# Expert weight streaming on the sync queue: transfers, semaphores and host layout regrouped into pairs of units

A Trainium2 kernel in raw Bass, reviewed for correctness before it was run.

## The reference

~~~python
import math
import jax, jax.numpy as jnp
from jax import lax
import numpy as np
D_MODEL = 1024
BATCH = 1
SEQ = 256
DEPTH = 1
N_META = 16
CONV_CH = D_MODEL
CONV_WIDTH = 31
RET_HEADS = 4
RET_DK = 256
RET_DV = 512
RET_CHUNK = 128
ROPE_BASE = 10000.0
COLS_CONV = 2 * CONV_CH
COLS_Q = RET_HEADS * RET_DK
COLS_K = RET_HEADS * RET_DK
COLS_V = RET_HEADS * RET_DV
COLS_G = RET_HEADS * RET_DV
COLS_GATE = 2 * D_MODEL
PROJ_COLS = COLS_CONV + COLS_Q + COLS_K + COLS_V + COLS_G + COLS_GATE
N_EXPERTS = 32
TOP_K = 4
D_EXPERT = D_MODEL
SWIGLU_LIMIT = 7.0
SWIGLU_ALPHA = 1.702
EXPERT_BLOCK = 128
EPS = 1e-5
kernel_name = "hybrid_conv_retention_moe_block"
def rmsnorm(x, w):
    x32 = x.astype(jnp.float32)
    y = x32 * lax.rsqrt(jnp.mean(x32 * x32, axis=-1, keepdims=True) + EPS)
    return (y * w.astype(jnp.float32)).astype(x.dtype)
def layernorm(x, w, b):
    x32 = x.astype(jnp.float32)
    mu = jnp.mean(x32, axis=-1, keepdims=True)
    xc = x32 - mu
    y = xc * lax.rsqrt(jnp.mean(xc * xc, axis=-1, keepdims=True) + EPS)
    return (y * w.astype(jnp.float32) + b.astype(jnp.float32)).astype(x.dtype)
def rotary(x, positions):
    d = x.shape[-1]
    inv_freq = ROPE_BASE ** (-jnp.arange(0, d, 2, dtype=jnp.float32) / d)
    ang = positions.astype(jnp.float32)[:, None] * inv_freq[None, :]
    cos = jnp.cos(ang)[None, :, None, :]
    sin = jnp.sin(ang)[None, :, None, :]
    x32 = x.astype(jnp.float32)
    x1, x2 = x32[..., : d // 2], x32[..., d // 2:]
    return jnp.concatenate([x1 * cos - x2 * sin, x2 * cos + x1 * sin], axis=-1)
def causal_depthwise_conv(u, w, b):
    out = lax.conv_general_dilated(
        u, w[:, None, :].astype(u.dtype), window_strides=(1,),
        padding=[(CONV_WIDTH - 1, 0)],
        dimension_numbers=("NWC", "WIO", "NWC"),
        feature_group_count=u.shape[-1])
    return out + b
def chunkwise_retention(q, k, v):
    Bsz, L, H, _ = q.shape
    C = RET_CHUNK
    pad = C - N_META
    padf = lambda t: jnp.pad(t.astype(jnp.float32), ((0, 0), (pad, 0), (0, 0), (0, 0)))
    q, k, v = padf(q), padf(k), padf(v)
    Lp = L + pad
    nC = Lp // C
    q = q.reshape(Bsz, nC, C, H, RET_DK)
    k = k.reshape(Bsz, nC, C, H, RET_DK)
    v = v.reshape(Bsz, nC, C, H, RET_DV)
    log_gamma = jnp.log1p(-jnp.exp2(-5.0 - jnp.arange(H, dtype=jnp.float32)))
    idx = jnp.arange(C, dtype=jnp.float32)
    diff = idx[:, None] - idx[None, :]
    decay_in = jnp.where(diff[None] >= 0,
                         jnp.exp(log_gamma[:, None, None] * jnp.maximum(diff, 0.0)[None]), 0.0)
    zeta = jnp.exp(log_gamma[None, :] * (C - 1 - idx)[:, None])
    xi = jnp.exp(log_gamma[None, :] * (idx + 1.0)[:, None])
    chunk_decay = jnp.exp(log_gamma * C)
    scores = jnp.einsum("bnihd,bnjhd->bnhij", q, k) * decay_in[None, None]
    inner = jnp.einsum("bnhij,bnjhe->bnihe", scores, v)
    kz = k * zeta[None, None, :, :, None]
    def step(R, inp):
        qc, kc, vc = inp
        cross = jnp.einsum("bihd,bhde->bihe", qc, R)
        R = R * chunk_decay[None, :, None, None] + jnp.einsum("bjhd,bjhe->bhde", kc, vc)
        return R, cross
    R0 = jnp.zeros((Bsz, H, RET_DK, RET_DV), jnp.float32)
    _, cross = lax.scan(step, R0, (q.transpose(1, 0, 2, 3, 4),
                                   kz.transpose(1, 0, 2, 3, 4),
                                   v.transpose(1, 0, 2, 3, 4)))
    cross = cross.transpose(1, 0, 2, 3, 4) * xi[None, None, :, :, None]
    y = (inner + cross).reshape(Bsz, Lp, H, RET_DV)
    return y[:, pad:]
def token_mixer(h, w_in, dw_w, dw_b, ln_w, ln_b, w_conv_out, b_conv_out, gn_w, w_ret_out, w_mix_out):
    Bsz, L, _ = h.shape
    z = h @ w_in
    splits = np.cumsum([COLS_CONV, COLS_Q, COLS_K, COLS_V, COLS_G]).tolist()
    z_conv, z_q, z_k, z_v, z_g, z_gate = jnp.split(z, splits, axis=-1)
    a, b = jnp.split(z_conv, 2, axis=-1)
    u = a * jax.nn.sigmoid(b)
    u = causal_depthwise_conv(u, dw_w, dw_b)
    u = jax.nn.silu(layernorm(u, ln_w, ln_b))
    y_conv = u @ w_conv_out + b_conv_out
    pos = jnp.arange(L)
    q = rotary(z_q.reshape(Bsz, L, RET_HEADS, RET_DK), pos) * (RET_DK ** -0.5)
    k = rotary(z_k.reshape(Bsz, L, RET_HEADS, RET_DK), pos)
    v = z_v.reshape(Bsz, L, RET_HEADS, RET_DV)
    y = chunkwise_retention(q, k, v)
    mu = jnp.mean(y, axis=-1, keepdims=True)
    yc = y - mu
    y = yc * lax.rsqrt(jnp.mean(yc * yc, axis=-1, keepdims=True) + EPS)
    y = y.reshape(Bsz, L, RET_HEADS * RET_DV) * gn_w.astype(jnp.float32)
    y_ret = (jax.nn.silu(z_g.astype(jnp.float32)) * y).astype(h.dtype) @ w_ret_out
    g_a, g_b = jnp.split(z_gate, 2, axis=-1)
    merged = jax.nn.sigmoid(g_a) * y_conv + jax.nn.sigmoid(g_b) * y_ret
    return merged @ w_mix_out
def moe_ffn(xn, w_router, b_router, w_gate_up, b_gate_up, w_down, b_down):
    Bsz, L, D = xn.shape
    T = Bsz * L
    xt = xn.reshape(T, D)
    logits = (xt @ w_router + b_router).astype(jnp.float32)
    top_v, top_i = lax.top_k(logits, TOP_K)
    gates = jax.nn.softmax(top_v, axis=-1)
    A = T * TOP_K
    e_flat = top_i.reshape(A)
    tok_flat = jnp.arange(A, dtype=jnp.int32) // TOP_K
    w_flat = gates.reshape(A)
    order = jnp.argsort(e_flat)
    e_sorted = e_flat[order]
    counts = jnp.bincount(e_flat, length=N_EXPERTS)
    starts = jnp.cumsum(counts) - counts
    pcounts = (counts + EXPERT_BLOCK - 1) // EXPERT_BLOCK * EXPERT_BLOCK
    pends = jnp.cumsum(pcounts)
    pstarts = pends - pcounts
    dest = pstarts[e_sorted] + (jnp.arange(A) - starts[e_sorted])
    n_blocks = -(-A // EXPERT_BLOCK) + N_EXPERTS
    P = n_blocks * EXPERT_BLOCK
    row_tok = jnp.full((P,), T, jnp.int32).at[dest].set(tok_flat[order])
    row_w = jnp.zeros((P,), jnp.float32).at[dest].set(w_flat[order])
    block_e = jnp.minimum(jnp.searchsorted(pends, jnp.arange(n_blocks) * EXPERT_BLOCK, side="right"),
                          N_EXPERTS - 1)
    x_pad = jnp.concatenate([xt, jnp.zeros((1, D), xt.dtype)], axis=0)
    xs = x_pad[row_tok].reshape(n_blocks, EXPERT_BLOCK, D)
    def expert_block(args):
        xb, e = args
        hgu = xb @ w_gate_up[e] + b_gate_up[e]
        h_gate, h_up = jnp.split(hgu, 2, axis=-1)
        h_gate = jnp.minimum(h_gate, SWIGLU_LIMIT)
        h_up = jnp.clip(h_up, -SWIGLU_LIMIT, SWIGLU_LIMIT)
        act = h_gate * jax.nn.sigmoid(SWIGLU_ALPHA * h_gate) * (h_up + 1.0)
        return act @ w_down[e] + b_down[e]
    ys = lax.map(expert_block, (xs, block_e)).reshape(P, D)
    out = jax.ops.segment_sum(ys * row_w[:, None], row_tok, num_segments=T + 1)[:T]
    return out.reshape(Bsz, L, D).astype(xn.dtype)
def setup_inputs(seed: int = 0) -> dict:
    key = jax.random.key(seed)
    ks = jax.random.split(key, 24)
    f32 = jnp.float32
    nrm = lambda k, shape, scale: jax.random.normal(k, shape, f32) * scale
    gain = lambda k, shape: 1.0 + 0.02 * jax.random.normal(k, shape, f32)
    return {
        "x": jax.random.normal(ks[0], (BATCH, SEQ, D_MODEL), f32),
        "meta_tokens": nrm(ks[1], (N_META, D_MODEL), 1.0),
        "norm_mix_w": gain(ks[2], (DEPTH, D_MODEL)),
        "w_in": nrm(ks[3], (DEPTH, D_MODEL, PROJ_COLS), D_MODEL ** -0.5),
        "conv_dw_w": nrm(ks[4], (DEPTH, CONV_WIDTH, CONV_CH), CONV_WIDTH ** -0.5),
        "conv_dw_b": nrm(ks[5], (DEPTH, CONV_CH), 0.02),
        "conv_ln_w": gain(ks[6], (DEPTH, CONV_CH)),
        "conv_ln_b": nrm(ks[7], (DEPTH, CONV_CH), 0.02),
        "w_conv_out": nrm(ks[8], (DEPTH, CONV_CH, D_MODEL), CONV_CH ** -0.5),
        "b_conv_out": nrm(ks[9], (DEPTH, D_MODEL), 0.02),
        "ret_gn_w": gain(ks[10], (DEPTH, RET_HEADS * RET_DV)),
        "w_ret_out": nrm(ks[11], (DEPTH, RET_HEADS * RET_DV, D_MODEL), (RET_HEADS * RET_DV) ** -0.5),
        "w_mix_out": nrm(ks[12], (DEPTH, D_MODEL, D_MODEL), D_MODEL ** -0.5),
        "norm_ffn_w": gain(ks[13], (DEPTH, D_MODEL)),
        "w_router": nrm(ks[14], (DEPTH, D_MODEL, N_EXPERTS), D_MODEL ** -0.5),
        "b_router": nrm(ks[15], (DEPTH, N_EXPERTS), 0.01),
        "w_gate_up": nrm(ks[16], (DEPTH, N_EXPERTS, D_MODEL, 2 * D_EXPERT), D_MODEL ** -0.5),
        "b_gate_up": nrm(ks[17], (DEPTH, N_EXPERTS, 2 * D_EXPERT), 0.02),
        "w_down": nrm(ks[18], (DEPTH, N_EXPERTS, D_EXPERT, D_MODEL), D_EXPERT ** -0.5),
        "b_down": nrm(ks[19], (DEPTH, N_EXPERTS, D_MODEL), 0.02),
        "norm_final_w": gain(ks[20], (D_MODEL,)),
    }
def reference(x, meta_tokens, norm_mix_w, w_in, conv_dw_w, conv_dw_b, conv_ln_w, conv_ln_b,
              w_conv_out, b_conv_out, ret_gn_w, w_ret_out, w_mix_out, norm_ffn_w,
              w_router, b_router, w_gate_up, b_gate_up, w_down, b_down, norm_final_w):
    Bsz = x.shape[0]
    meta = jnp.broadcast_to(meta_tokens[None].astype(x.dtype), (Bsz, N_META, x.shape[-1]))
    h = jnp.concatenate([meta, x], axis=1)
    for layer in range(DEPTH):
        h = h + token_mixer(rmsnorm(h, norm_mix_w[layer]), w_in[layer], conv_dw_w[layer],
                            conv_dw_b[layer], conv_ln_w[layer], conv_ln_b[layer],
                            w_conv_out[layer], b_conv_out[layer], ret_gn_w[layer],
                            w_ret_out[layer], w_mix_out[layer])
        h = h + moe_ffn(rmsnorm(h, norm_ffn_w[layer]), w_router[layer], b_router[layer],
                        w_gate_up[layer], b_gate_up[layer], w_down[layer], b_down[layer])
    out = rmsnorm(h, norm_final_w)
    return out[:, N_META:]
_drawn_inputs = setup_inputs
def setup_inputs(seed=0):
    import zlib
    import numpy as np
    out = dict(_drawn_inputs(seed))
    spreads = {}
    factors = {'b_gate_up': 5.497, 'b_down': 6.367, 'norm_final_w': 2.958}
    for name, (base, spread) in spreads.items():
        noise = np.random.default_rng([zlib.crc32(name.encode()), seed]).standard_normal(out[name].shape)
        drawn = base * np.exp(spread * noise) if base else spread * noise
        out[name] = __import__('jax').numpy.asarray(drawn.astype(out[name].dtype))
    for name, factor in factors.items():
        out[name] = (out[name] * factor).astype(out[name].dtype)
    return out
~~~

## The kernel before

This version passed the check below.

Parts that the change does not touch are left out, as marked.

~~~python
from contextlib import ExitStack
import concourse.bass as bass
from concourse import mybir
F32 = mybir.dt.float32
I32 = mybir.dt.int32
U32 = mybir.dt.uint32
R32 = mybir.dt.float32r
BF16 = mybir.dt.bfloat16
ALU = mybir.AluOpType
ACT = mybir.ActivationFunctionType
AX_X = mybir.AxisListType.X
P = 128
D = 1024
KC = D // P
META = 16
REAL = 256
TT = REAL // P
TALL = META + REAL
TAPS = 31
PADL = TAPS - 1 - META
HEADS = 4
DK = 256
DV = 512
VC = DV // P
UNIT = 256
HID = 512
NE = 32
TOPK = 4
SLOTS = 64
MAXB = 48
LOADS = 12
AHEAD = 4
HW = KC * UNIT // 2
HS = 4
PARTS = 3
EPS = 1e-5
LIMIT = 7.0
ALPHA = 1.702
TAP0, LNW, LNB, BCO, GNW = 0, 256, 264, 272, 280
NPAR = 296
# ... lines 41 to 54 left out
def build_block(nc, a, out):
    with ExitStack() as ctx:
        def sb(name, shape, dt=F32):
            return ctx.enter_context(nc.sbuf_tensor(name, shape, dt))
        def sem(name):
            return ctx.enter_context(nc.semaphore(name))
        pb = ctx.enter_context(nc.psum_tensor("pb", [P, 8, 512], F32))
# ... lines 62 to 68 left out
        scratch = sb("scratch", [P, 11296])
        split_w = sb("split_w", [P, 2 * HS * HW])
        whi = nc.alloc_sbuf_tensor_at("whi", [P, HS, HW], R32, offset=nc.sbuf_base - 8 * HS * HW)
        wlo = nc.alloc_sbuf_tensor_at("wlo", [P, HS, HW], R32, offset=nc.sbuf_base - 4 * HS * HW)
# ... lines 73 to 97 left out
        def pair_of(rows, n):
            views = [parts[0:rows, pair_at[0] + c * n:pair_at[0] + (c + 1) * n] for c in range(2)]
            pair_at[0] += 2 * n
            return views
        nhi, nlo = (v.rearrange("p (k n) -> p k n", k=KC) for v in pair_of(P, KC * TALL))
        gslot = stat[:, 21:22]
# ... lines 104 to 106 left out
        hotT = ubuf[:, 1536:1536 + REAL]
        flat = scratch[:, :]
        at = [0]
        def tmp(*shape):
            n = 1
            for s in shape:
                n *= s
            v = flat[:, at[0]:at[0] + n]
            at[0] += n
            assert at[0] <= 11296
            if len(shape) == 2:
                v = v.rearrange("p (a b) -> p a b", a=shape[0])
            return v
        decay = tmp(HEADS, TALL)
        cos = tmp(TALL)
# ... lines 122 to 134 left out
        sigb = tmp(2, TALL)
        dflat = flat[:, early:]
        hm = dflat[:, 0:D]
        xn = dflat[:, D:4 * D].rearrange("p (a b) -> p a b", a=3)
        wmb = dflat[:, 4 * D:5 * D]
        prow = dflat[:, 5 * D:5 * D + 384].rearrange("p (a b) -> p a b", a=3)
        junk1 = dflat[:, 5 * D + 384:6 * D + 384]
        sq = flat[:, 0:KC * REAL].rearrange("p (a b) -> p a b", a=KC)
        sga = flat[:, 4096:4096 + KC * REAL].rearrange("p (a b) -> p a b", a=KC)
        sgb = flat[:, 6144:6144 + KC * REAL].rearrange("p (a b) -> p a b", a=KC)
        rflat = rT[:, :, :].rearrange("p a b -> p (a b)")
        lnd = flat[:, KC * REAL:(KC + 1) * REAL].rearrange("p (t n) -> p t n", t=TT)
        brows = rflat[0:3 * NE, 0:3 * D]
        gatehot = flat[:, 0:TT * SLOTS].rearrange("p (a b) -> p a b", a=TT)
        hg = flat[0:SLOTS, 256:256 + HID]
        hu = flat[0:SLOTS, 768:768 + HID]
        sig = flat[0:SLOTS, 1280:1280 + HID]
        gates = flat[:, 1792:1792 + REAL]
        pick = flat[:, 2048:3072]
        act = pick[0:SLOTS, :].rearrange("p (s n) -> p s n", s=2)
        at[0] = 3072
        wr = tmp(KC, NE)
        brb, nblk, pend = tmp(NE), tmp(NE), tmp(NE)
        lg, mask, gdense, slot = (tmp(TT, NE) for _ in range(4))
        top, topf, gate4 = tmp(TT, 8), tmp(TT, TOPK), tmp(TT, TOPK)
        assert at[0] <= 4096
        xres = ring[:, 5, :, :].rearrange("p a b -> p (a b)").rearrange("p (a b) -> p a b", a=TT)
        x3 = flat[:, 8192:8192 + PARTS * TT * D // 2].bitcast(BF16).rearrange("p (q a b) -> p q a b", q=PARTS, a=TT)
        junk2 = rflat[:, 4096:5120]
        xn2 = yret[:, :, :].rearrange("p a b -> p (a b)").rearrange("p (a b) -> p a b", a=TT)
        xn2T = ring[:, 4, :, :]
        osb = rflat[:, KC * REAL:2 * KC * REAL].rearrange("p (a b) -> p a b", a=TT)
        nwb = cv[:, :, :].rearrange("p a b -> p (a b)").rearrange("p (a b) -> p a b", a=2)
        x_in, meta_in, wmb_in = sem("x_in"), sem("meta_in"), sem("wmb_in")
        eid_in, par_in, bias_in, tab_in, rout_in, nwb_in = (sem(n) for n in ("eid_in", "par_in", "bias_in", "tab_in", "rout_in", "nwb_in"))
        landed = [sem(f"landed{s}") for s in range(6)]
        e_in = [sem(f"e_in{s}") for s in range(LOADS)]
        e_first = [sem(f"e_first{s}") for s in range(AHEAD)]
        consts = sem("consts")
        masked = sem("masked")
        cols = sem("cols")
        colse = sem("colse")
        a_full, b_full = sem("a_full"), sem("b_full")
        a_free, b_free = sem("a_free"), sem("b_free")
        sq_done, vr_done, pow_done, xn_done = (sem(n) for n in ("sq_done", "vr_done", "pow_done", "xn_done"))
        sig_done = sem("sig_done")
        conv_step = sem("conv_step")
        nlo_done = sem("nlo_done")
        m_hi, m_lo = sem("m_hi"), sem("m_lo")
        m_used = sem("m_used")
        rope_done, rope_step = sem("rope_done"), sem("rope_step")
        vt_done, v_done = sem("vt_done"), sem("v_done")
        sc_done, s_done, y_done = sem("sc_done"), sem("s_done"), sem("y_done")
        gn_step, gv_done, gp_done, yn_done = sem("gn_step"), sem("gv_done"), sem("gp_done"), sem("yn_done")
        yt_done, rt_done = sem("yt_done"), sem("rt_done")
        sum1, sum2, sum3 = sem("sum1"), sem("sum2"), sem("sum3")
        xc_done, lsq_done, lnv_done, lnp_done, lnd_done, lnx_done, ln_done = (
            sem(n) for n in ("xc_done", "lsq_done", "lnv_done", "lnp_done", "lnd_done", "lnx_done", "ln_done"))
        gb_done, merged = sem("gb_done"), sem("merged")
# ... lines 194 to 196 left out
        rank_step = sem("rank_step")
        w_used = sem("w_used")
        lgt_read = sem("lgt_read")
        hid_done = sem("hid_done")
# ... lines 201 to 211 left out
        w_ro = a["w_ret_out"][0].rearrange("(k p) n -> p k n", p=P)
        w_mo = a["w_mix_out"][0].rearrange("(k p) n -> p k n", p=P)
        w_gu, w_dn = a["w_gate_up"], a["w_down"]
        def expert_src(e, of, i):
            if isinstance(e, int):
                return of[e, i, :, :]
            return of[bass.ds(e, 1), i, :, :].rearrange("o p n -> p (o n)")
        UC = D // UNIT
        U_A, U_B = 0, UC
        U_Q, U_K, U_V, U_G, U_GA, U_GB = 2 * UC, 3 * UC, 4 * UC, 6 * UC, 8 * UC, 9 * UC
        GATE0 = 2 * UC + 6 * HEADS
        RET0, CONV0 = GATE0 + 2 * UC, GATE0 + 3 * UC
        LRET, LCONV, LMIX = RET0, RET0 + 2 * UC, RET0 + 3 * UC
        def place(u):
            s = (u + 4) % 6
            return s, sum(1 for v in range(u + 1) if (v + 4) % 6 == s)
        def bank_sems(f):
            return (b_full, b_free) if f % 2 else (a_full, a_free)
        def m_raw(u, c):
            s = place(u)[0]
            return ring[:, s, :, :].rearrange("p a b -> p (a b)")[:, c * HW:(c + 1) * HW]
        def first_place(n):
            return split_w[:, n * 2 * D:(n + 1) * 2 * D]
        def place_at(n):
            if n < 2:
                return pair_w[:, n * 2 * D:(n + 1) * 2 * D]
            if n < 4:
                return rflat[:, (n - 2) * 2 * D:(n - 1) * 2 * D]
            if n in (6, 7):
                return flat[:, 4096 + (n - 6) * 2 * D:4096 + (n - 5) * 2 * D]
            return ring[:, n - 4 if n < 6 else n - 6, :, :].rearrange("p a b -> p (a b)")
        block = ctx.enter_context(nc.Block())
        @block.sync
        def _(sp):
            def load(u, src, col):
                s = place(u)[0]
                if u >= 6:
                    before_ = u - 6
                    if before_ < RET0:
                        sp.wait_ge(m_lo, 2 * before_ + 2)
                    elif before_ < LMIX:
                        f = RET0 + (before_ - LRET) // 2 if before_ < LCONV else CONV0 + before_ - LCONV
                        sp.wait_ge(bank_sems(f)[0], 2 * (f // 2) + 2)
                sp.dma_start(ring[:, s, :, :], src[:, :, col * UNIT:col * UNIT + UNIT]).then_inc(landed[s], 16)
            def first_unit(n):
                sp.dma_start(first_place(n), expert_src(0, w_gu, n)).then_inc(e_first[n], 16)
            def unit(n, e, of, i):
                sp.dma_start(place_at(n), expert_src(e, of, i)).then_inc(e_in[n], 16)
            xr = a["x"][0].rearrange("(t p) n -> p t n", p=P)
            sp.dma_start(hm[0:META, :], a["meta_tokens"]).then_inc(meta_in, 16)
            sp.dma_start(hx[:, 0, :], xr[:, 0, :]).then_inc(x_in, 16)
            sp.dma_start(wmb, a["norm_mix_w"][0:1, :].to_broadcast([P, D])).then_inc(wmb_in, 16)
            sp.dma_start(hx[:, 1, :], xr[:, 1, :]).then_inc(x_in, 16)
            for i in range(UC):
                load(2 * i, w_in, U_B + i)
                load(2 * i + 1, w_in, U_A + i)
            for h in range(HEADS):
                u = 2 * UC + 6 * h
                load(u, w_in, U_Q + h)
                load(u + 1, w_in, U_K + h)
                for c in range(2):
                    load(u + 2 + c, w_in, U_V + 2 * h + c)
                for c in range(2):
                    load(u + 4 + c, w_in, U_G + 2 * h + c)
            for g in range(UC):
                load(GATE0 + 2 * g, w_in, U_GA + g)
                load(GATE0 + 2 * g + 1, w_in, U_GB + g)
            for r in range(UC):
                if r == 3:
                    sp.wait_ge(a_full, RET0)
                    sp.wait_ge(b_full, RET0)
                    for n in range(AHEAD):
                        first_unit(n)
                    unit(0, 0, w_gu, 4)
                    unit(1, 0, w_gu, 5)
                load(LRET + 2 * r, w_ro[:, 0:KC, :], r)
                load(LRET + 2 * r + 1, w_ro[:, KC:2 * KC, :], r)
            for i in range(UC):
                load(LCONV + i, w_co, i)
            for n in range(UC):
                if n == 2:
                    sp.wait_ge(a_full, CONV0)
                    sp.wait_ge(b_full, CONV0)
                    unit(2, 0, w_gu, 6)
                    unit(3, 0, w_gu, 7)
                load(LMIX + n, w_mo, n)
            sp.wait_ge(a_full, 48)
            sp.wait_ge(b_full, 48)
            sp.dma_start(wr, a["w_router"][0].rearrange("(k p) n -> p k n", p=P)).then_inc(rout_in, 16)
            sp.dma_start(brb, a["b_router"][0:1, :].to_broadcast([P, NE])).then_inc(rout_in, 16)
            sp.dma_start(nwb[:, 0, :], a["norm_ffn_w"][0:1, :].to_broadcast([P, D])).then_inc(nwb_in, 16)
            sp.dma_start(nwb[:, 1, :], a["norm_final_w"].rearrange("(o n) -> o n", o=1)[0:1, :]
                         .to_broadcast([P, D])).then_inc(nwb_in, 16)
            unit(4, 0, w_dn, 0)
            unit(5, 0, w_dn, 1)
            sp.wait_ge(merged, KC)
            unit(6, 1, w_gu, 0)
            unit(7, 1, w_gu, 1)
            sp.wait_ge(a_full, 49)
            unit(8, 1, w_gu, 2)
            sp.wait_ge(a_full, 50)
            unit(9, 1, w_gu, 3)
            sp.wait_ge(b_full, 50)
            sp.wait_ge(lgt, 2)
            unit(10, 0, w_dn, 2)
            sp.wait_ge(x3_rdy, TT + PARTS - 1)
            unit(11, 0, w_dn, 3)
            sp.wait_ge(table_done, 4)
            rounds = sp.value_load(nblocks[0:1, 0:1], min_val=NE - 2, max_val=MAXB - 3)
            last = sp.value_load(nblocks[0:1, 1:2], min_val=NE - 1, max_val=MAXB - 2)
            def reload(b, n, e, of, j):
                sp.wait_ge(w_used, LOADS * b + (n + AHEAD + 1))
                unit(n, e, of, j)
            with sp.Fori(0, rounds) as b:
                e0 = sp.value_load(table[0:1, bass.ds(b + 2, 1)], min_val=0, max_val=NE - 1)
                e1 = sp.value_load(table[0:1, bass.ds(b + 3, 1)], min_val=0, max_val=NE - 1)
                for n in range(4):
                    reload(b, n, e0, w_gu, 4 + n)
                for n in range(4, 6):
                    reload(b, n, e0, w_dn, n - 4)
                for n in range(6, 10):
                    reload(b, n, e1, w_gu, n - 6)
                for n in range(10, 12):
                    reload(b, n, e0, w_dn, n - 8)
            el = sp.value_load(table[0:1, bass.ds(last + 1, 1)], min_val=0, max_val=NE - 1)
            for n in range(4):
                reload(rounds, n, el, w_gu, 4 + n)
            for n in range(4, 8):
                reload(rounds, n, el, w_dn, n - 4)
            outr = out[0].rearrange("(t p) n -> p t n", p=P)
            for t in range(TT):
                sp.wait_ge(out_rdy, t + 1)
                sp.dma_start(outr[:, t, :], osb[:, t, :]).then_inc(out_in, 16)
            sp.wait_ge(out_in, 16 * TT)
        @block.gpsimd
        def _(pool):
            pool.memset(ident[:, :], 0.0).then_inc(consts, 1)
            pool.memset(ones[:, :], 1.0).then_inc(consts, 1)
            pool.memset(before[:, :], 1.0).then_inc(consts, 1)
            pool.memset(mhalf[:, :], -0.5).then_inc(consts, 1)
            pool.wait_ge(consts, 3)
            pool.affine_select(out=ident[:, :], in_=ident[:, :], compare_op=ALU.not_equal, fill=1.0,
                               base=0, pattern=[[-1, P]], channel_multiplier=1).then_inc(masked, 1)
            pool.affine_select(out=before[:, :], in_=before[:, :], compare_op=ALU.is_gt, fill=0.0,
                               base=0, pattern=[[1, P]], channel_multiplier=-1).then_inc(masked, 1)
            pool.iota(iota_s[:, :], [[1, SLOTS]], base=1, channel_multiplier=0,
                      allow_small_or_imprecise_dtypes=True).then_inc(consts, 1)
            pool.iota(iota_e[:, :], [[1, NE]], base=0, channel_multiplier=0,
                      allow_small_or_imprecise_dtypes=True).then_inc(consts, 1)
            pool.iota(iota_b[:, :], [[1, MAXB]], base=0, channel_multiplier=0,
# ... lines 362 to 366 left out
            def rsqrt(o, v, n):
                return pool.tensor_tensor(o, v, mhalf[0:v.shape[0], 0:1].to_broadcast([v.shape[0], n]), ALU.pow)
            pool.wait_ge(consts, 4)
            for t in range(3):
                rows = META if t == 2 else P
                pool.wait_ge(vr_done, t + 1)
                rsqrt(stat[0:rows, 6 + t:7 + t], stat[0:rows, 3 + t:4 + t], 1).then_inc(pow_done, 1)
# ... lines 374 to 385 left out
        def _(pe):
            def copyT(o, i, n):
                return pe.transpose(o, i, ident[0:n, 0:n])
            pe.wait_ge(masked, 2)
            pe.wait_ge(par_in, 16 * 7)
            for r, n in enumerate((P, P, NPAR - 2 * P)):
                copyT(pb[:, 0, r * P:r * P + n], prow[0:n, r, :], n).then_inc(cols, 1)
            for t in (0, 1, 2):
                pe.wait_ge(xn_done, t + 1)
                n = META if t == 2 else P
                for k in range(KC):
                    o = pb[:, 1, k * META:(k + 1) * META] if t == 2 else pb[:, 4 + 2 * t + k // 4, (k % 4) * P:(k % 4 + 1) * P]
                    ins = copyT(o, xn[0:n, t, k * P:(k + 1) * P], n)
                ins.then_inc(cols, 1)
            pe.wait_ge(nlo_done, 3)
            def project(u, f, rhs):
# ... lines 402 to 405 left out
                for j in range(2):
                    for k in range(KC):
                        ins = pe.matmul(pb[:, 2 * (f % 2) + j, 0:REAL], ring[:, s, k, j * P:(j + 1) * P], rhs[:, k, :],
                                        start=(k == 0), stop=(k == KC - 1))
                    ins.then_inc(full, 1)
            def split_project(n, odd, fill, bank, t0, free, full):
                pe.wait_ge(free, 2 * fill)
                for c in range(2):
                    pe.wait_ge(m_lo, n + c)
                    x = 2 * odd + c
                    for j in range(2):
                        for k in range(KC // 2):
                            wh, wl = (w[:, x, k * UNIT + j * P:k * UNIT + (j + 1) * P] for w in (whi, wlo))
                            first, last = c == 0 and k == 0, c == 1 and k == KC // 2 - 1
                            kc = c * KC // 2 + k
                            o, xh, xl = pb[:, bank + j, 0:TALL - t0], nhi[:, kc, t0:TALL], nlo[:, kc, t0:TALL]
                            pe.matmul(o, wh, xh, start=first, stop=False)
                            pe.matmul(o, wh, xl, start=False, stop=False)
                            ins = pe.matmul(o, wl, xh, start=False, stop=last)
# ... lines 425 to 428 left out
            with pe.Fori(0, 4) as i:
                split_project(4 * i + 1, 0, i + 1, 0, 0, a_free, a_full)
                split_project(4 * i + 3, 1, i + 1, 2, 0, b_free, b_full)
            def turn_y(h1):
# ... lines 433 to 438 left out
            with pe.Fori(0, HEADS) as h:
                split_project(12 * h + 17, 0, 3 * h + 5, 0, META, a_free, a_full)
                split_project(12 * h + 19, 1, 3 * h + 5, 2, 0, b_free, b_full)
                split_project(12 * h + 21, 0, 3 * h + 6, 0, 0, a_free, a_full)
# ... lines 443 to 474 left out
            for g in range(UC):
                split_project(2 * GATE0 + 4 * g + 1, 0, g + 17, 0, META, a_free, a_full)
                split_project(2 * GATE0 + 4 * g + 3, 1, g + 17, 2, META, b_free, b_full)
                if g == 0:
# ... lines 479 to 484 left out
            for r in range(UC):
# ... lines 486 to 491 left out
                for j in range(2):
                    for k in range(2 * KC):
                        s = place(LRET + 2 * r + k // KC)[0]
                        ins = pe.matmul(pb[:, 2 * (f % 2) + j, 0:REAL], ring[:, s, k % KC, j * P:(j + 1) * P],
                                        rT[:, VC + k, :], start=(k == 0), stop=(k == 2 * KC - 1))
                    ins.then_inc(full, 1)
# ... lines 498 to 512 left out
            for n in range(UC):
                s, use = place(LMIX + n)
                pe.wait_ge(landed[s], 16 * use)
                for t in range(TT):
                    for k in range(KC):
                        ins = pe.matmul(pb[:, n, t * UNIT:(t + 1) * UNIT], yret[:, k, t * P:(t + 1) * P],
                                        ring[:, s, k, :], start=(k == 0), stop=(k == KC - 1))
                ins.then_inc((a_full, b_full)[n // 2], 1)
            for t in range(TT):
                pe.wait_ge(xn_done, 4 + t)
# ... lines 523 to 526 left out
            for t in range(TT):
                pe.wait_ge(x2e, t + 1)
                for k in range(KC):
                    ins = pe.matmul(pb[:, 4 + t, 0:NE], xn2T[:, k, t * P:(t + 1) * P], wr[:, k, :],
                                    start=(k == 0), stop=(k == KC - 1))
                ins.then_inc(lgt, 1)
            pe.wait_ge(route, 2)
            pe.wait_ge(lgt_read, 2)
            pe.matmul(pb[:, 6, 0:NE], before[:, :], mask[:, 0, :], start=True, stop=True).then_inc(rank_step, 1)
            pe.matmul(pb[:, 6, NE:2 * NE], before[:, :], mask[:, 1, :], start=True, stop=False).then_inc(rank_step, 1)
            pe.matmul(pb[:, 6, NE:2 * NE], ones[:, :], mask[:, 0, :], start=False, stop=True).then_inc(rank_step, 1)
            pe.matmul(pb[:, 6, 2 * NE:3 * NE], ones[:, :], mask[:, 0, :], start=True, stop=False).then_inc(rank_step, 1)
            pe.matmul(pb[:, 6, 2 * NE:3 * NE], ones[:, :], mask[:, 1, :], start=False, stop=True).then_inc(rank_done, 1)
            def gather():
                for k in range(KC):
                    for n in range(PARTS * TT):
                        ins = pe.matmul(pb[:, 7, k * SLOTS:(k + 1) * SLOTS], x3[:, n % PARTS, n // PARTS, k * P:(k + 1) * P],
                                        onehot[:, n // PARTS, :], start=(n == 0), stop=(n == PARTS * TT - 1))
                ins.then_inc(gathered, 1)
            def unit_of(n, turn):
                if turn is None:
                    pe.wait_ge(e_first[n], 16)
                    w = first_place(n)
                else:
                    pe.wait_ge(e_in[n], 16 * turn + 16)
                    w = place_at(n)
                return w.rearrange("p (k n) -> p k n", k=2)
            def hidden(s, n0, turn, n=None):
                bank = 4 + s
                if n is not None:
                    pe.wait_ge(min_rdy, n)
                    pe.wait_ge(clip_rdy, n)
                for u in range(2):
                    pe.matmul(pb[u * SLOTS:(u + 1) * SLOTS, bank, :], pick_e[:, :],
                              bias3[:, u * D + s * HID:u * D + (s + 1) * HID],
                              start=True, stop=False, skip_group_check=True)
                for i in range(4):
                    w = unit_of(n0 + i, turn)
                    for k in range(2):
                        for u in range(2):
                            ins = pe.matmul(pb[u * SLOTS:(u + 1) * SLOTS, bank, :], xT[:, 2 * i + k, :],
                                            w[:, k, u * HID:(u + 1) * HID], start=False,
                                            stop=(i == 3 and k == 1), skip_group_check=True)
                    ins.then_inc(w_used, 1)
            def turn_act(s, n):
                pe.wait_ge(act_rdy, n)
                for c in range(4):
                    o, i = pb[:, 7, c * SLOTS:(c + 1) * SLOTS], act[:, s, c * P:(c + 1) * P]
                    if c:
                        ins = pe.transpose(o, i, ident[0:SLOTS, 0:SLOTS])
                    else:
                        pe.matmul(o, i, ident[0:SLOTS, 0:SLOTS], start=True, stop=True)
                ins.then_inc(turned, 1)
            def down(s, n0, turn):
                for i in range(2):
                    w = unit_of(n0 + i, turn)
                    for k in range(2):
                        for c in range(2):
                            ins = pe.matmul(pb[c * SLOTS:(c + 1) * SLOTS, 6, :], actT[:, s, 2 * i + k, :],
                                            w[:, k, c * HID:(c + 1) * HID], start=False,
                                            stop=(s == 1 and i == 1 and k == 1), skip_group_check=True)
                    ins.then_inc(w_used, 1)
                return ins
            def down_bias():
                for c in range(2):
                    ins = pe.matmul(pb[c * SLOTS:(c + 1) * SLOTS, 6, :], pick_e[:, :],
                                    bias3[:, 2 * D + c * HID:2 * D + (c + 1) * HID],
                                    start=True, stop=False, skip_group_check=True)
                ins.then_inc(sel_used, 1)
# ... lines 596 to 601 left out
            def scatter(stop):
                for t in range(TT):
                    for c in range(2):
                        rows = slice(c * SLOTS, (c + 1) * SLOTS)
                        ins = pe.matmul(pb[:, 2 * t + c, :], hotT[rows, t * P:(t + 1) * P], ysb[rows, :],
                                        start=False, stop=stop, skip_group_check=True)
                return ins
            pe.wait_ge(x3_rdy, TT + PARTS - 1)
            pe.wait_ge(hot_rdy, 2)
            gather()
            pe.wait_ge(h2_done, 4)
            for t in range(TT):
                for c in range(2):
                    pe.matmul(pb[:, 2 * t + c, :], ident[:, :], hx[:, t, c * 512:(c + 1) * 512],
                              start=True, stop=False, skip_group_check=True)
            pe.wait_ge(b3_step, 6)
# ... lines 618 to 655 left out
        def _(sc):
# ... lines 657 to 663 left out
            for t in range(3):
                rows_ = META if t == 2 else P
                if t == 2:
                    sc.wait_ge(meta_in, 16)
                else:
                    sc.wait_ge(x_in, 32)
                if t:
                    sc.wait_ge(sq_done, t)
# ... lines 672 to 709 left out
            for i in range(UC):
# ... lines 711 to 713 left out
                for j in range(2):
                    sc.wait_ge(a_full, u + (1 + j))
                    sc.activation(sigb[:, j, :], pb[:, j, 0:TALL], ACT.Sigmoid).then_inc(a_free, 1)
                high(u + 2, 1)
# ... lines 718 to 722 left out
            for h in range(HEADS):
# ... lines 724 to 726 left out
                for j in range(2):
                    sc.wait_ge(a_full, 6 * h + (9 + j))
                    sc.activation(qraw[:, j, :], pb[:, j, 0:REAL], ACT.Copy).then_inc(a_free, 1)
                high(u + 2, 1)
# ... lines 731 to 747 left out
                for j in range(2):
                    sc.wait_ge(a_full, 6 * h + (13 + j))
                    sc.activation(sg[:, j, :], pb[:, j, 0:REAL], ACT.Silu).then_inc(a_free, 1)
                high(u + 6, 1)
# ... lines 752 to 781 left out
            for t in range(TT):
                if t:
                    sc.wait_ge(sq_done, 3 + t)
                sc.activation(junk2, hx[:, t, :], ACT.Square, accum_out=stat[:, t:t + 1]).then_inc(sq_done, 1)
            for t in range(TT):
                sc.wait_ge(xn_done, 4 + t)
# ... lines 788 to 813 left out
            def weigh(b, used):
                sc.wait_ge(w_used, used)
                sc.wait_ge(scat_done, b + 1)
                sc.wait_ge(gslot_rdy, b + 1)
# ... lines 818 to 839 left out
        def _(dve):
# ... lines 841 to 845 left out
            for c in (22, 23):
                dve.memset(stat[:, c:c + 1], 0.0).then_inc(b_free, 1)
            dve.wait_ge(wmb_in, 16)
            for t in range(3):
                variance(t, META if t == 2 else P, t + 1)
# ... lines 851 to 879 left out
            def gated_input(i):
                for j in range(2):
                    dve.wait_ge(b_full, 2 * i + (1 + j))
                    dve.wait_ge(a_free, 2 * i + (3 + j))
                    dve.tensor_tensor(upad[:, 2 * i + j, PADL:PADL + TALL], pb[:, 2 + j, 0:TALL],
                                      sigb[:, j, :], ALU.mult).then_inc(b_free, 1)
            def convolve(first, last):
                for q in range(first, last):
                    i, w, j = q // (2 * TAPS), q % (2 * TAPS) // 2, q % 2
# ... lines 889 to 913 left out
            def gate_y(h):
# ... lines 915 to 917 left out
                for c in range(VC):
                    dve.wait_ge(yt_done, 4 * h1 - (2 if c < 2 else 0))
                    w = par[:, GNW + h * VC + c:GNW + h * VC + c + 1]
                    dve.scalar_tensor_tensor(out=rT[:, (h + 1) * VC + c, :],
# ... lines 922 to 1052 left out
            for c in range(2):
                part = cv[:, c * KC // 2:(c + 1) * KC // 2, :]
                dve.tensor_tensor(part, part, pb[:, 4:5, 0:REAL].to_broadcast([P, KC // 2, REAL]), ALU.mult).then_inc(lnx_done, 1)
            gated_ret(3)
            dve.wait_ge(a_free, 2 * UC + 6 * HEADS + 2 * UC + 2)
# ... lines 1058 to 1067 left out
            for n in range(UC):
                dve.wait_ge((a_full, b_full)[n // 2], 49 + n % 2)
                o = hx[:, :, n * UNIT:(n + 1) * UNIT]
                dve.tensor_tensor(o, o, pb[:, n, :].rearrange("p (t n) -> p t n", t=TT), ALU.add).then_inc(h2_done, 1)
# ... lines 1072 to 1131 left out
            def pick_rows(b):
                col = tabf[:, b:b + 1] if isinstance(b, int) else tabf[:, bass.ds(b, 1)]
                dve.tensor_scalar(pick_e[:, :], eid[:, :], col, None, ALU.is_equal).then_inc(sel_rdy, 1)
            def tokens(n):
# ... lines 1136 to 1146 left out
            for t in range(TT):
# ... lines 1148 to 1150 left out
                do(dve.tensor_tensor(hot4[:, t], hot4[:, t], gate4[:, t, :].rearrange("p (k o) -> p k o", o=1)
                                     .to_broadcast([P, TOPK, NE]), ALU.mult))
                do(dve.tensor_reduce(gdense[:, t, :], hot4[:, t].rearrange("p k e -> p e k"), AX_X, ALU.add))
            dve.wait_ge(table_done, 4)
            last = dve.value_load(nblocks[0:1, 1:2], min_val=NE - 1, max_val=MAXB - 2)
            def gate_rows(n, e):
                first = isinstance(e, int)
                for t in range(TT):
                    dve.tensor_scalar(gatehot[:, t, :], iota_s[:, :], slot[:, t, e:e + 1] if first else slotc[:, t:t + 1],
                                      gdense[:, t, e:e + 1] if first else gdense[:, t, bass.ds(e, 1)],
                                      ALU.is_equal, ALU.mult).then_inc(gh_rdy, 1)
                dve.wait_ge(gh_rdy, 2 * n + 2)
            def next_rows(n, e):
                if isinstance(e, int):
                    here, ahead = slot[:, :, e:e + 1], off[:, n:n + 1]
                else:
                    here, ahead = slot[:, :, bass.ds(e, 1)], off[:, bass.ds(n, 1)]
                dve.tensor_scalar(slotc[:, :].rearrange("p (t o) -> p t o", o=1), here, ahead, None,
# ... lines 1169 to 1173 left out
            def activate(s, n, used):
                dve.wait_ge(w_used, used)
                if not isinstance(n, int):
                    dve.wait_ge(act_rdy, n - 1)
# ... lines 1178 to 1191 left out
            with dve.Fori(0, last) as b:
                e1 = dve.value_load(table[0:1, bass.ds(b + 2, 1)], min_val=0, max_val=NE - 1)
                e2 = dve.value_load(table[0:1, bass.ds(b + 3, 1)], min_val=0, max_val=NE - 1)
                activate(1, 2 * b + 2, LOADS * b + 8)
                tokens(b + 2)
                dve.wait_ge(sel_used, b + 1)
                pick_rows(b + 1)
                slots_hot(b)
                gate_rows(b + 1, e1)
                next_rows(b + 2, e2)
                activate(0, 2 * b + 3, LOADS * b + 14)
            activate(1, 2 * last + 2, LOADS * last + 8)
            slots_hot(last)
            for t in range(TT):
                variance(t, P, 6 + t)
            for t in range(TT):
                dve.wait_ge(pow_done, 6 + t)
                dve.scalar_tensor_tensor(out=osb[:, t, :], in0=pb[:, 2 * t:2 * t + 2, :].rearrange("p a b -> p (a b)"),
                                         scalar=stat[:, 6 + t:7 + t], in1=nwb[:, 1, :], op0=ALU.mult,
                                         op1=ALU.mult).then_inc(out_rdy, 1)
NAMES = ["x", "meta_tokens", "norm_mix_w", "w_in", "conv_dw_w", "conv_dw_b", "conv_ln_w", "conv_ln_b", "w_conv_out",
         "b_conv_out", "ret_gn_w", "w_ret_out", "w_mix_out", "norm_ffn_w", "w_router", "b_router", "w_gate_up",
         "b_gate_up", "w_down", "b_down", "norm_final_w"]
def shape_tables():
    import numpy as np
    f = np.float32
    inv = (f(10000.0) ** (-np.arange(0, DK, 2, dtype=f) / f(DK))).astype(f)
    ang = (inv[:, None] * np.arange(TALL, dtype=f)[None, :]).astype(f)
    lg = np.log1p(-np.exp2(-5.0 - np.arange(HEADS)))
    n = np.arange(TALL)[None, :] - np.arange(P)[:, None]
    dec = np.where(n[:, None, :] >= 0, np.exp(lg[None, :, None] * np.maximum(n, 0)[:, None, :]), 0.0) * DK ** -0.5
    rows = np.arange(P)
    eid = np.where(rows < 3 * NE, rows % NE, -1).astype(f)[:, None].repeat(SLOTS, 1)
    return {"eid": np.ascontiguousarray(eid), "cos": np.cos(ang).astype(f), "sin": np.sin(ang).astype(f), "decay": np.ascontiguousarray(dec.astype(f))}
def expert_units(w_gate_up, w_down):
    gu = w_gate_up[0].reshape(NE, 4, 2, P, 2, 2, HID).transpose(0, 5, 1, 3, 2, 4, 6).reshape(NE, 8, P, 2 * D)
    dn = w_down[0].reshape(NE, 4, 2, P, D).transpose(0, 1, 3, 2, 4).reshape(NE, 4, P, 2 * D)
    return {"w_gate_up": gu, "w_down": dn}
def kernel(**inputs):
    import numpy as np
    import concourse.bacc as bacc
    from concourse.bass_utils import run_bass_kernel_spmd as run
    nc = bacc.Bacc("TRN2", target_bir_lowering=False, num_devices=1)
    arrays, aps = {}, {}
    tables = shape_tables()
    tables.update(expert_units(np.asarray(inputs["w_gate_up"]), np.asarray(inputs["w_down"])))
    for name in dict.fromkeys(NAMES + list(tables)):
        arr = np.ascontiguousarray(tables[name] if name in tables else inputs[name])
        arrays[f"in_{name}"] = arr
        aps[name] = nc.dram_tensor(f"in_{name}", arr.shape, mybir.dt.from_np(arr.dtype), kind="ExternalInput").ap()
    out = nc.dram_tensor("out_0", (1, REAL, D), F32, kind="ExternalOutput").ap()
    build_block(nc, aps, out)
    return run(nc, [arrays], core_ids=[0]).results[0]["out_0"]
~~~

## The change

The change halves the number of DMA transfers that stream the MoE expert weights. Each transfer now carries two adjacent 1 MiB units, so `place_at` and `first_place` take a `count`, `expert_units` lays two units side by side per partition row, and one semaphore covers each pair. The tensor engine still consumes single units, waiting on `e_in[n // 2]` or `e_first[n // 2]`. The reload waits move to the later unit of each pair, so that a buffer pair is refilled only when both halves are used.

~~~diff
--- before.py
+++ after.py
@@ -167,10 +167,10 @@
         nwb = cv[:, :, :].rearrange("p a b -> p (a b)").rearrange("p (a b) -> p a b", a=2)
         x_in, meta_in, wmb_in = sem("x_in"), sem("meta_in"), sem("wmb_in")
         eid_in, par_in, bias_in, tab_in, rout_in, nwb_in = (sem(n) for n in ("eid_in", "par_in", "bias_in", "tab_in", "rout_in", "nwb_in"))
         landed = [sem(f"landed{s}") for s in range(6)]
-        e_in = [sem(f"e_in{s}") for s in range(LOADS)]
-        e_first = [sem(f"e_first{s}") for s in range(AHEAD)]
+        e_in = [sem(f"e_in{s}") for s in range(LOADS // 2)]
+        e_first = [sem(f"e_first{s}") for s in range(AHEAD // 2)]
         consts = sem("consts")
         masked = sem("masked")
         cols = sem("cols")
         colse = sem("colse")
@@ -229,18 +229,19 @@
             return (b_full, b_free) if f % 2 else (a_full, a_free)
         def m_raw(u, c):
             s = place(u)[0]
             return ring[:, s, :, :].rearrange("p a b -> p (a b)")[:, c * HW:(c + 1) * HW]
-        def first_place(n):
-            return split_w[:, n * 2 * D:(n + 1) * 2 * D]
-        def place_at(n):
+        def first_place(n, count=1):
+            return split_w[:, n * 2 * D:(n + count) * 2 * D]
+        def place_at(n, count=1):
             if n < 2:
-                return pair_w[:, n * 2 * D:(n + 1) * 2 * D]
+                return pair_w[:, n * 2 * D:(n + count) * 2 * D]
             if n < 4:
-                return rflat[:, (n - 2) * 2 * D:(n - 1) * 2 * D]
+                return rflat[:, (n - 2) * 2 * D:(n - 2 + count) * 2 * D]
             if n in (6, 7):
-                return flat[:, 4096 + (n - 6) * 2 * D:4096 + (n - 5) * 2 * D]
-            return ring[:, n - 4 if n < 6 else n - 6, :, :].rearrange("p a b -> p (a b)")
+                return flat[:, 4096 + (n - 6) * 2 * D:4096 + (n - 6 + count) * 2 * D]
+            first = n - 4 if n < 6 else n - 6
+            return ring[:, first:first + count, :, :].rearrange("p s a b -> p (s a b)")
         block = ctx.enter_context(nc.Block())
         @block.sync
         def _(sp):
             def load(u, src, col):
@@ -252,17 +253,12 @@
                     elif before_ < LMIX:
                         f = RET0 + (before_ - LRET) // 2 if before_ < LCONV else CONV0 + before_ - LCONV
                         sp.wait_ge(bank_sems(f)[0], 2 * (f // 2) + 2)
                 sp.dma_start(ring[:, s, :, :], src[:, :, col * UNIT:col * UNIT + UNIT]).then_inc(landed[s], 16)
-            def first_unit(n):
-                sp.dma_start(first_place(n), expert_src(0, w_gu, n)).then_inc(e_first[n], 16)
-            def unit(n, e, of, i):
-                sp.dma_start(place_at(n), expert_src(e, of, i)).then_inc(e_in[n], 16)
-            xr = a["x"][0].rearrange("(t p) n -> p t n", p=P)
-            sp.dma_start(hm[0:META, :], a["meta_tokens"]).then_inc(meta_in, 16)
-            sp.dma_start(hx[:, 0, :], xr[:, 0, :]).then_inc(x_in, 16)
-            sp.dma_start(wmb, a["norm_mix_w"][0:1, :].to_broadcast([P, D])).then_inc(wmb_in, 16)
-            sp.dma_start(hx[:, 1, :], xr[:, 1, :]).then_inc(x_in, 16)
+            def first_pair(n):
+                sp.dma_start(first_place(n, 2), expert_src(0, w_gu, n // 2)).then_inc(e_first[n // 2], 16)
+            def pair(n, e, of, i):
+                sp.dma_start(place_at(n, 2), expert_src(e, of, i // 2)).then_inc(e_in[n // 2], 16)
             for i in range(UC):
                 load(2 * i, w_in, U_B + i)
                 load(2 * i + 1, w_in, U_A + i)
             for h in range(HEADS):
@@ -279,66 +275,57 @@
             for r in range(UC):
                 if r == 3:
                     sp.wait_ge(a_full, RET0)
                     sp.wait_ge(b_full, RET0)
-                    for n in range(AHEAD):
-                        first_unit(n)
-                    unit(0, 0, w_gu, 4)
-                    unit(1, 0, w_gu, 5)
+                    for n in range(0, AHEAD, 2):
+                        first_pair(n)
+                    pair(0, 0, w_gu, 4)
                 load(LRET + 2 * r, w_ro[:, 0:KC, :], r)
                 load(LRET + 2 * r + 1, w_ro[:, KC:2 * KC, :], r)
             for i in range(UC):
                 load(LCONV + i, w_co, i)
             for n in range(UC):
                 if n == 2:
                     sp.wait_ge(a_full, CONV0)
                     sp.wait_ge(b_full, CONV0)
-                    unit(2, 0, w_gu, 6)
-                    unit(3, 0, w_gu, 7)
+                    pair(2, 0, w_gu, 6)
                 load(LMIX + n, w_mo, n)
             sp.wait_ge(a_full, 48)
             sp.wait_ge(b_full, 48)
             sp.dma_start(wr, a["w_router"][0].rearrange("(k p) n -> p k n", p=P)).then_inc(rout_in, 16)
             sp.dma_start(brb, a["b_router"][0:1, :].to_broadcast([P, NE])).then_inc(rout_in, 16)
             sp.dma_start(nwb[:, 0, :], a["norm_ffn_w"][0:1, :].to_broadcast([P, D])).then_inc(nwb_in, 16)
             sp.dma_start(nwb[:, 1, :], a["norm_final_w"].rearrange("(o n) -> o n", o=1)[0:1, :]
                          .to_broadcast([P, D])).then_inc(nwb_in, 16)
-            unit(4, 0, w_dn, 0)
-            unit(5, 0, w_dn, 1)
+            pair(4, 0, w_dn, 0)
             sp.wait_ge(merged, KC)
-            unit(6, 1, w_gu, 0)
-            unit(7, 1, w_gu, 1)
-            sp.wait_ge(a_full, 49)
-            unit(8, 1, w_gu, 2)
+            pair(6, 1, w_gu, 0)
             sp.wait_ge(a_full, 50)
-            unit(9, 1, w_gu, 3)
+            pair(8, 1, w_gu, 2)
             sp.wait_ge(b_full, 50)
             sp.wait_ge(lgt, 2)
-            unit(10, 0, w_dn, 2)
             sp.wait_ge(x3_rdy, TT + PARTS - 1)
-            unit(11, 0, w_dn, 3)
+            pair(10, 0, w_dn, 2)
             sp.wait_ge(table_done, 4)
             rounds = sp.value_load(nblocks[0:1, 0:1], min_val=NE - 2, max_val=MAXB - 3)
             last = sp.value_load(nblocks[0:1, 1:2], min_val=NE - 1, max_val=MAXB - 2)
             def reload(b, n, e, of, j):
-                sp.wait_ge(w_used, LOADS * b + (n + AHEAD + 1))
-                unit(n, e, of, j)
+                sp.wait_ge(w_used, LOADS * b + (n + AHEAD + 2))
+                pair(n, e, of, j)
             with sp.Fori(0, rounds) as b:
                 e0 = sp.value_load(table[0:1, bass.ds(b + 2, 1)], min_val=0, max_val=NE - 1)
                 e1 = sp.value_load(table[0:1, bass.ds(b + 3, 1)], min_val=0, max_val=NE - 1)
-                for n in range(4):
-                    reload(b, n, e0, w_gu, 4 + n)
-                for n in range(4, 6):
-                    reload(b, n, e0, w_dn, n - 4)
-                for n in range(6, 10):
-                    reload(b, n, e1, w_gu, n - 6)
-                for n in range(10, 12):
-                    reload(b, n, e0, w_dn, n - 8)
+                reload(b, 0, e0, w_gu, 4)
+                reload(b, 2, e0, w_gu, 6)
+                reload(b, 4, e0, w_dn, 0)
+                reload(b, 6, e1, w_gu, 0)
+                reload(b, 8, e1, w_gu, 2)
+                reload(b, 10, e0, w_dn, 2)
             el = sp.value_load(table[0:1, bass.ds(last + 1, 1)], min_val=0, max_val=NE - 1)
-            for n in range(4):
-                reload(rounds, n, el, w_gu, 4 + n)
-            for n in range(4, 8):
-                reload(rounds, n, el, w_dn, n - 4)
+            reload(rounds, 0, el, w_gu, 4)
+            reload(rounds, 2, el, w_gu, 6)
+            reload(rounds, 4, el, w_dn, 0)
+            reload(rounds, 6, el, w_dn, 2)
             outr = out[0].rearrange("(t p) n -> p t n", p=P)
             for t in range(TT):
                 sp.wait_ge(out_rdy, t + 1)
                 sp.dma_start(outr[:, t, :], osb[:, t, :]).then_inc(out_in, 16)
@@ -544,12 +531,12 @@
                                         onehot[:, n // PARTS, :], start=(n == 0), stop=(n == PARTS * TT - 1))
                 ins.then_inc(gathered, 1)
             def unit_of(n, turn):
                 if turn is None:
-                    pe.wait_ge(e_first[n], 16)
+                    pe.wait_ge(e_first[n // 2], 16)
                     w = first_place(n)
                 else:
-                    pe.wait_ge(e_in[n], 16 * turn + 16)
+                    pe.wait_ge(e_in[n // 2], 16 * turn + 16)
                     w = place_at(n)
                 return w.rearrange("p (k n) -> p k n", k=2)
             def hidden(s, n0, turn, n=None):
                 bank = 4 + s
@@ -1223,10 +1210,10 @@
     rows = np.arange(P)
     eid = np.where(rows < 3 * NE, rows % NE, -1).astype(f)[:, None].repeat(SLOTS, 1)
     return {"eid": np.ascontiguousarray(eid), "cos": np.cos(ang).astype(f), "sin": np.sin(ang).astype(f), "decay": np.ascontiguousarray(dec.astype(f))}
 def expert_units(w_gate_up, w_down):
-    gu = w_gate_up[0].reshape(NE, 4, 2, P, 2, 2, HID).transpose(0, 5, 1, 3, 2, 4, 6).reshape(NE, 8, P, 2 * D)
-    dn = w_down[0].reshape(NE, 4, 2, P, D).transpose(0, 1, 3, 2, 4).reshape(NE, 4, P, 2 * D)
+    gu = w_gate_up[0].reshape(NE, 2, 2, 2, P, 2, 2, HID).transpose(0, 6, 1, 4, 2, 3, 5, 7).reshape(NE, 4, P, 4 * D)
+    dn = w_down[0].reshape(NE, 2, 2, 2, P, D).transpose(0, 1, 4, 2, 3, 5).reshape(NE, 2, P, 4 * D)
     return {"w_gate_up": gu, "w_down": dn}
 def kernel(**inputs):
     import numpy as np
     import concourse.bacc as bacc
~~~

## The check

The check is the build for the chip, then a run in the instruction-level simulator with its race detector on. The run must end, and the outputs must be finite and agree with the reference within bounds. The ways it can end:

A. it passes
B. a data race: two accesses to the same memory (SBUF, PSUM or DRAM) that nothing orders, a PSUM bank conflict among them
C. a semaphore race: a wait that different increments can meet, or an increment or clear that is not ordered with a wait and can change what the wait sees
D. deadlock or hang: instructions wait on each other for ever, whether the build finds the cycle, the simulator stops, or the run times out
E. NaN or inf turns up in an output or on the way
F. wrong values: finite, but they differ from the reference by more than the check allows
G. a read of memory that was never written or still holds another tile's data, or an access out of bounds
H. the build refuses the kernel: no space, an operand or instruction that the hardware rules do not allow, or a check of the builder such as low-precision accumulation
I. the chip stops the program with an error

## The review, before the run

**Start of the sync program (least trust).** The third hunk replaces `first_unit` and `unit` by `first_pair` and `pair`. It also removes the five lines after them: `xr = ...`, the DMA of `a["meta_tokens"]` into `hm`, both DMAs into `hx`, and the `wmb` broadcast. No added line brings them back. The hunk header `-252,17 +253,12` matches 9 lines removed and 4 added. The later offsets (279 to 275, 544 to 531, 1223 to 1210) leave no room for an insertion elsewhere.

Those DMAs were the visible producers of three semaphores:
- `x_in` got 2 × 16 = 32, exactly what `sc.wait_ge(x_in, 32)` asks.
- `meta_in` got 16, what `sc.wait_ge(meta_in, 16)` asks.
- `wmb_in` got 16, what `dve.wait_ge(wmb_in, 16)` asks.

All three waits remain in unchanged code. The old counts already equal the thresholds, so a second producer in the omitted parts is very unlikely.

Following the engines from there:
- ScalarE stops at t = 0 on `x_in`, before the Square pass, so no sum of squares is produced.
- VectorE stops at `wmb_in`, before `variance`, so `vr_done` stays 0.
- GpSimd stops at `pool.wait_ge(vr_done, t + 1)`.
- TensorE does its `prow` transposes, then stops at `pe.wait_ge(xn_done, t + 1)`.
- Sync issues ring loads 0 to 5, then stops for u = 6 at `sp.wait_ge(m_lo, 2)`. That split is work of the stalled compute engines.

Nothing can move. The waits also stand in front of the unwritten `hx`, `hm` and `wmb`, so a NaN or uninitialised read is not reached first.

**Host layout: safe.** Gate/up axes become (e, i2, i1, k, p, u, s, hid), transposed to (e, s, i2, p, i1, k, u, hid). Pair index is 2s + i2, and unit i1 sits at columns i1·2D. The old unit index 4s + i therefore maps to `i // 2`. For down, (e, i2, p, i1, k, n) agrees too. Shapes (NE, 4, P, 4D) and (NE, 2, P, 4D) match the sources that `pair` indexes.

**Places: safe.** With count 2, `place_at` covers `pair_w` 0 to 4D, `rflat` 0 to 4D, and `flat` 4096 to 8192, ending where `x3` begins. Ring pairs are (0,1), (2,3) and (4,5). The slices are contiguous, so merging `s a b` is legal. `first_place` pairs are 0 to 4D and 4D to 8D of `split_w`, the same bytes as four single units.

**First loads: safe.** Pair 8 waits for `a_full` 50, the later of the two old waits. Pair 10 waits for `lgt` 2 and `x3_rdy`, so the `xn2T` slot and the `xres` slot are both free. Pairs 0, 2, 4 and 6 keep the gates both units had.

**Reload counts: safe.** Unit n needed `LOADS * b + n + 5`. The pair needs unit n + 1, that is n + 6, which `n + AHEAD + 2` gives. Consumption is in order: pair 10 waits for 12b + 16, reachable with the weights already resident. Both units of each pair were reloaded equally often, including the tail (0 to 7), so `16 * turn + 16` still holds per pair.

**Semaphores: safe.** There are 6 `e_in` and 2 `e_first`; indices n // 2 reach 5 and 1. A pair's next DMA is issued only after both units of its previous fill were consumed, so increments from two fills cannot mix.

**Numerics and build.** Values and accumulation order are untouched. A row is 16 KiB contiguous, over 128 partitions, well under the HWDGE descriptor limit in the Trainium skill's "DMA: Bandwidth & Descriptors". No remaining line uses `xr`.

The pairing itself closes on every count. The missing producers at the head of the sync queue do not.

Chances: A 3%, B 1%, C 1%, D 91%, E 0.5%, F 0.5%, G 1.5%, H 1%, I 0.5%.

Forecast: D

## The result

The version deadlocked.

~~~text
DeadlockException: Deadlock detected!
simulate(): machine quiescent with 54 timeline(s) still parked — deadlock:
  core 0 I-2088: parked on DeviceAcquire { device: Engine { engine: Activation, component: WAIT_STAGE }, role: OTHER, parts: DeviceParts { mask: 65535, mode: 0 } }
  core 0 I-2088: parked on SemWait { wait: SyncWait { sync_type: semaphore, id: 100, ant_name: Some("x_in"), wait_mode: sem_ge_imm, wait_value: Some(32), wait_reg: None }, receive_overhead_ns: 8 }
  core 0 I-2090: parked on DeviceAcquire { device: Engine { engine: Activation, component: WAIT_STAGE }, role: OTHER, parts: DeviceParts { mask: 65535, mode: 0 } }
  core 0 I-2618: parked on SemWait { wait: SyncWait { sync_type: semaphore, id: 102, ant_name: Some("wmb_in"), wait_mode: sem_ge_imm, wait_value: Some(16), wait_reg: None }, receive_overhead_ns: 11 }
  core 0 I-368: parked on SemWait { wait: SyncWait { sync_type: semaphore, id: 132, ant_name: Some("vr_done"), wait_mode: sem_ge_imm, wait_value: Some(1), wait_reg: None }, receive_overhead_ns: 35 }
  core 0 I-370: parked on DeviceAcquire { device: Engine { engine: Pool, component: WAIT_STAGE }, role: OTHER, parts: DeviceParts { mask: 65535, mode: 0 } }
  core 0 I-372: parked on DeviceAcquire { device: Engine { engine: Pool, component: WAIT_STAGE }, role: OTHER, parts: DeviceParts { mask: 65535, mode: 0 } }
  core 0 I-374: parked on DeviceAcquire { device: Engine { engine: Pool, component: WAIT_STAGE }, role: OTHER, parts: DeviceParts { mask: 65535, mode: 0 } }
  core 0 I-376: parked on DeviceAcquire { device: Engine { engine: Pool, component: WAIT_STAGE }, role: OTHER, parts: DeviceParts { mask: 65535, mode: 0 } }
  core 0 I-378: parked on DeviceAcquire { device: Engine { engine: Pool, component: WAIT_STAGE }, role: OTHER, parts: DeviceParts { mask: 65535, mode: 0 } }
  core 0 I-380: parked on DeviceAcquire { device: Engine { engine: Pool, component: WAIT_STAGE }, role: OTHER, parts: DeviceParts { mask: 65535, mode: 0 } }
  core 0 I-382: parked on DeviceAcquire { device: Engine { engine: Pool, component: WAIT_STAGE }, role: OTHER, parts: DeviceParts { mask: 65535, mode: 0 } }
  core 0 I-384: parked on DeviceAcquire { device: Engine { engine: Pool, component: WAIT_STAGE }, role: OTHER, parts: DeviceParts { mask: 65535, mode: 0 } }
  core 0 I-399: parked on DeviceAcquire { device: Engine { engine: PE, compone
~~~

## The repair

A later version passed the same check. Against the failing version:

~~~diff
--- before.py
+++ after.py
@@ -252,18 +252,23 @@
                         sp.wait_ge(m_lo, 2 * before_ + 2)
                     elif before_ < LMIX:
                         f = RET0 + (before_ - LRET) // 2 if before_ < LCONV else CONV0 + before_ - LCONV
                         sp.wait_ge(bank_sems(f)[0], 2 * (f // 2) + 2)
                 sp.dma_start(ring[:, s, :, :], src[:, :, col * UNIT:col * UNIT + UNIT]).then_inc(landed[s], 16)
             def first_pair(n):
                 sp.dma_start(first_place(n, 2), expert_src(0, w_gu, n // 2)).then_inc(e_first[n // 2], 16)
             def pair(n, e, of, i):
                 sp.dma_start(place_at(n, 2), expert_src(e, of, i // 2)).then_inc(e_in[n // 2], 16)
+            xr = a["x"][0].rearrange("(t p) n -> p t n", p=P)
+            sp.dma_start(hm[0:META, :], a["meta_tokens"]).then_inc(meta_in, 16)
+            sp.dma_start(hx[:, 0, :], xr[:, 0, :]).then_inc(x_in, 16)
+            sp.dma_start(wmb, a["norm_mix_w"][0:1, :].to_broadcast([P, D])).then_inc(wmb_in, 16)
+            sp.dma_start(hx[:, 1, :], xr[:, 1, :]).then_inc(x_in, 16)
             for i in range(UC):
                 load(2 * i, w_in, U_B + i)
                 load(2 * i + 1, w_in, U_A + i)
             for h in range(HEADS):
                 u = 2 * UC + 6 * h
                 load(u, w_in, U_Q + h)
                 load(u + 1, w_in, U_K + h)
                 for c in range(2):
                     load(u + 2 + c, w_in, U_V + 2 * h + c)
~~~

## Why

**The fault.** The third hunk replaces the helpers `first_unit` and `unit` by `first_pair` and `pair`. In the same stretch it deletes the five lines that opened the sync program, and no added line restores them:

- `xr = a["x"][0].rearrange("(t p) n -> p t n", p=P)`
- the DMA of `a["meta_tokens"]` into `hm[0:META, :]`, which added 16 to `meta_in`
- the DMAs of `xr[:, 0, :]` and `xr[:, 1, :]` into `hx`, which each added 16 to `x_in`
- the broadcast of `norm_mix_w` into `wmb`, which added 16 to `wmb_in`

The waits stayed. Before the change, 2 × 16 met `sc.wait_ge(x_in, 32)`, and a single 16 met each of `sc.wait_ge(meta_in, 16)` and `dve.wait_ge(wmb_in, 16)`. After it, no printed line increments any of the three.

**How the message comes about.** This is not a cycle. It is a chain whose root waits have no producer.

- ScalarE: the loop `for t in range(3)` takes the `else` branch at t = 0, `sc.wait_ge(x_in, 32)`. I-2088 is parked on `x_in` with `wait_value: Some(32)`.
- VectorE: `dve.wait_ge(wmb_in, 16)` stands before the first `variance(...)` call. I-2618 is parked on `wmb_in` with 16.
- GpSimd: `pool.wait_ge(vr_done, t + 1)` asks for 1 at t = 0. I-368 is parked on `vr_done` with 1. The body of `variance` is left out, but its calls stand behind the VectorE wait. GpSimd is therefore a victim, one step further down.

The Activation and Pool entries of the form `DeviceAcquire ... WAIT_STAGE` fit instructions queued behind these waits, except the one for I-2088, which is the waiting instruction itself. The `meta_in` wait comes only at t = 2, behind the `x_in` wait, so ScalarE never reaches it. It is equally without a producer.

In the sync program, the load of u = 6 comes after the deleted place and waits for `m_lo` to reach 2. With the compute engines stopped, that is where sync would be expected to park.

**The repair.** It puts the five lines back between `pair` and the first `for i in range(UC)` loop, and it changes nothing else. The two `x_in` DMAs give 32 again, and `meta_in` and `wmb_in` get 16 each. This cures the fault. The DMAs also deliver the data that `hm`, `hx` and `wmb` hold, so removing the waits instead would have exposed unwritten memory (not run).

The pairing has nothing to do with the deadlock. The repaired version keeps all of these and passes:

- the halved `e_in` and `e_first` lists
- `place_at(n, count)` and `first_place(n, count)`
- the reload threshold `LOADS * b + (n + AHEAD + 2)`
- the merged initial loads
- the new `expert_units` layout

**What is not settled.** The printed message breaks off at I-399, a TensorE entry. The semaphores on which TensorE and sync stood are therefore inferred from the code. The message prints wait targets and not current values, so the zeros also come from the code.

## On a chip

It would hang on a chip as well: the waits ask for increments that no DMA is issued to make, so the run would be expected to end in a timeout (not run). This rests on the code and on the Trainium skill's "Debugging Trainium Hangs", which lists unsatisfiable semaphore waits among the usual causes of kernel-level hangs.

## The review in hindsight

The review was right in both cause and letter. The deciding step was to read the removed lines of the third hunk as separate from the helper rewrite: "No added line brings them back." It then checked by arithmetic that nothing had been moved elsewhere, using the hunk header (9 lines removed, 4 added) and the later line offsets.

It next set the lost increments against the waits that remained: 32 on `x_in`, 16 on `meta_in`, 16 on `wmb_in`. Its remark that "The old counts already equal the thresholds" argued against a second producer in the parts left out. The tool's three printed semaphore waits, `x_in` 32, `wmb_in` 16 and `vr_done` 1, are the ones it predicted for ScalarE, VectorE and GpSimd.

Its verdict that the pairing was sound is borne out by the repair, which leaves the pairing as it was. Its account of TensorE and of sync at u = 6 is plausible, but the cut-off message does not confirm it.

## What to carry to other kernels

When a change rewrites helper functions, account for every removed line next to them, and use the added lines of all hunks, with their line counts and offsets, to tell a move from a deletion. For each deleted DMA or instruction that carries `then_inc`, find the waits on that semaphore and confirm that another producer still reaches the threshold and that the data behind those waits is still written. In a deadlock dump, look first for a wait whose semaphore has no producer at all. Entries queued in an engine's wait stage behind such a wait, and waits further down the chain, are consequences.
